# A change to a kernel

A Trainium2 kernel in raw Bass. Each change is traced through the code before it is run; then its result is given, and at the end why.

## The inputs

From the reference program:

~~~python
D_MODEL = 1024
BATCH = 1
SEQ = 256
DEPTH = 2
GRID_W = 64
CTX_LEN = 256
N_HEADS = 8
N_KV_HEADS = 2
HEAD_DIM = 128
Q_PER_KV = N_HEADS // N_KV_HEADS
ROPE_THETA = 10000.0
Q_BLOCK = 128
GLA_HEADS = 4
GLA_DK = D_MODEL // 2 // GLA_HEADS
GLA_DV = D_MODEL // GLA_HEADS
GLA_RANK = 16
GLA_TAU = 16.0
GLA_CHUNK = 64
CONV_CH = D_MODEL
CONV_WIDTH = 31
D_FF = -(-8 * D_MODEL // (3 * 256)) * 256
ALPHA = (2.0 * DEPTH) ** 0.25
BETA = (8.0 * DEPTH) ** -0.25
NORM_EPS = 1e-6
ATT_Q = N_HEADS * HEAD_DIM
ATT_KV = N_KV_HEADS * HEAD_DIM
GLA_K = GLA_HEADS * GLA_DK
GLA_V = GLA_HEADS * GLA_DV
N_BRANCH = 3
MEM_SPLITS = (ATT_KV, ATT_KV, GLA_K, GLA_V, 2 * GLA_RANK)
REST_SPLITS = (ATT_Q, GLA_K, GLA_V, 2 * CONV_CH, N_BRANCH * D_MODEL)
MEM_COLS = sum(MEM_SPLITS)
IN_COLS = MEM_COLS + sum(REST_SPLITS)
D_MIX = D_MODEL
N_MIXERS = 4
D_GROUP = D_MIX // N_MIXERS
MLA_HEADS = 4
MLA_Q_RANK = D_MODEL // 4
MLA_KV_RANK = D_MODEL // 8
MLA_NOPE = 64
MLA_ROPE = 32
CONV_WIDTH_2 = 3
def setup_inputs(seed=0):
    out = dict(first_inputs(seed))
    for name, value in second_inputs(seed + 1).items():
        if name != "x":
            out[name + "_2"] = value
    return out
def setup_inputs(seed=0):
    import zlib
    import numpy as np
    out = dict(_drawn_inputs(seed))
    spreads = {}
    factors = {'ctx': 4.276,
     'c_ctx': 3.286,
     'b_ada': 3.908,
     'q_norm': 38.585,
     'k_norm': 40.969,
     'gla_w_a2': 8.0,
     'gla_b_a': 5.518,
     'gla_norm': 58.639,
     'conv_b_dw': 8.0,
     'conv_ln_g': 35.425,
     'conv_ln_b': 30.262,
     'mla_q_norm_2': 3.652}
    for name, (base, spread) in spreads.items():
        noise = np.random.default_rng([zlib.crc32(name.encode()), seed]).standard_normal(out[name].shape)
        drawn = base * np.exp(spread * noise) if base else spread * noise
        out[name] = jnp.asarray(drawn.astype(out[name].dtype))
    for name, factor in factors.items():
        out[name] = (out[name] * factor).astype(out[name].dtype)
    return out
~~~

## The kernel

This version passes the check below. Parts that the changes do not touch are left out, as marked.

~~~python
import concourse.bass as bass
import numpy as np
from concourse import mybir
from concourse.alu_op_type import AluOpType as ALU
from contextlib import ExitStack
P = 128
D = 1024
KC = D // P
S = 256
QT = S // P
CTX, LAT = 0, 1
DEPTH = 2
EPS = 1e-6
ALPHA = (2.0 * DEPTH) ** 0.25
HEADS, KVH, DH = 8, 2, 128
GH, GDK, GDV, RANK, TAU = 4, 128, 256, 16, 16.0
TAPS = 31
PAD = TAPS // 2
FF = 2816
FC = FF // P
HALF = FC // 2
# ... lines 22 to 30 left out
TILES = 8
SLOTS = 3
ADA_COLS = 256
ADA_CHUNKS = ADA_COLS // P
ADA_GROUPS = 6 * D // ADA_COLS
ADA_LOADS = KC * ADA_CHUNKS // TILES
# ... lines 37 to 43 stand in the diff
                  ("conv_w", 8 * TAPS)):
    VEC1[_name] = sum(n for _, n in VEC1.values()), _n
N_VEC1 = sum(n for _, n in VEC1.values())
# ... lines 47 to 61 left out
GLR = 32 + RANK
# ... lines 63 to 67 left out
    def up(self, name, k=1):
        self.of[name] = self.of.get(name, 0) + k
        return self.of[name]
    def at(self, name):
        return self.of.get(name, 0)
def spread(units, steps):
    return [[u for k, u in enumerate(units) if k * steps // len(units) == j] for j in range(steps)]
def attention_fill(l, s):
    units = [("qg", c) for c in range(GH)] + [("glr", 0)] + [("vg", c) for c in range(GH)]
# ... lines 77 to 79 left out
def gla_fill(l, s):
    units = [("cy", c) for c in range(KC)]
    if s == LAT:
        units += [("r", c) for c in range(KC)]
    if l == 0:
        groups = [(0, g) for g in range(16, ADA_GROUPS)] + [(1, g) for g in range(4)] if s == CTX else [(1, g) for g in range(14, ADA_GROUPS)]
        units += [("ada", g) for g in groups]
# ... lines 87 to 94 stand in the diff
    U8 = mybir.dt.uint8
    ACT = mybir.ActivationFunctionType
    AXX = mybir.AxisListType.X
    with ExitStack() as ctx:
# ... lines 99 to 106 left out
        h_hi = sb("h_hi", [P, KC, S], F32R)
        h_lo = sb("h_lo", [P, KC, S], F32R)
# ... lines 109 to 141 left out
        Q = view(arena1, 0, HEADS, S)
        K = view(arena1, 2048, KVH, 2 * S)
        V = view(arena1, 3072, 2 * QT, KVH * DH)
        state = view(arena1, 4096, 2, GH, GDV)
        KG = view(arena1, 6144, GH, S)
# ... lines 147 to 149 left out
        CV = view(arena2, KC * (S + 2 * PAD), KC, S)
        W = CV
# ... lines 152 to 154 left out
        glr = view(arena2, pt_at + 8 * S, S)
        assert pt_at + 9 * S <= 8192
        Z = view(arena2, 0, 2 * GH, S)
        DL = view(arena2, 0, 2, GH, S)
        B = view(arena2, 2048, 2 * GH, S)
        A = view(arena2, 4096, GH, QT, S)
# ... lines 161 to 163 left out
        osq = view(arena2, 0, KC, S)
        hsq = view(arena1, 7168, KVH + HEADS, S)
# ... lines 166 to 200 left out
        aux = [ctx.enter_context(nc.psum_tensor(f"aux{i}", [P, 512], F32)) for i in range(4)]
# ... lines 202 to 220 left out
        sems = {name: sem(name) for name in NAMES}
        block = ctx.enter_context(nc.Block())
        class Place:
            def __init__(self):
                self.n = Tally()
# ... lines 226 to 231 stand in the diff
                    return base
                return self.turn * PER_HALF[name] + base
            def up(self, name, k=1):
                return self.value(name, self.n.up(name, k))
            def now(self, name):
                return self.value(name, self.n.at(name))
# ... lines 238 to 245 left out
            def leave(self):
                self.turn = None
                for name, k in PER_HALF.items():
                    if self.n.at(name) != self.start.get(name, 0):
                        assert self.n.at(name) - self.start.get(name, 0) == k, (name, self.n.at(name) - self.start.get(name, 0), k)
# ... lines 251 to 256 stand in the diff
            sp.dma_start(cvec[:, :, :], cvec_in).then_inc(sems["c_landed"], 16)
# ... lines 258 to 266 left out
            with sp.Fori(1, LOADS // SLOTS) as i:
                for s in range(SLOTS):
                    sp.wait_ge(sems["lo_ready"], i * SLOTS + (s + 1 - SLOTS))
# ... lines 270 to 275 left out
        def _(pool):
# ... lines 277 to 282 left out
        def _(pe):
            at = Place()
            n = at.n
            def weight(tiles=1):
                t = at.tile
                at.tile += tiles
                load, k = divmod(t, TILES)
                if k == 0:
                    pe.wait_ge(sems["lo_ready"], at.value("lo_ready", load + 1))
                cols = slice(k * P, (k + tiles) * P)
                return w_hi[:, load % SLOTS, cols], w_lo[:, load % SLOTS, cols], k == 0 and load > 0
            def used(mm, first):
                if first:
                    mm.then_inc(sems["w_used"], 1)
            def bank():
                c = n.up("lin_done")
                if c > 4:
                    pe.wait_ge(sems["lin_evac"], at.value("lin_evac", c - 4))
                return at.next_bank()
            def done(mm):
                mm.then_inc(sems["lin_done"], 1)
            def dense(hi, lo, ready=None, kcs=KC):
                o = bank()[:, 0:S]
                for k in range(kcs):
                    whi, wlo, first = weight()
                    if ready:
                        pe.wait_ge(sems[ready[0]], at.value(ready[0], ready[1] + k + 1))
                    used(pe.matmul(o, whi, hi[:, k, :], start=k == 0, stop=False), first)
# ... lines 311 to 316 stand in the diff
                    whi, wlo, first = weight(2)
                    for tt, o in enumerate(banks):
                        xhi, xlo = h_hi[:, k, tt * P:(tt + 1) * P], h_lo[:, k, tt * P:(tt + 1) * P]
# ... lines 320 to 326 left out
            def ada(group):
                o = bank()
                for k in range(KC):
                    whi, wlo, first = weight(ADA_CHUNKS)
# ... lines 331 to 336 left out
                pe.wait_ge(sems["lin_evac"], at.value("lin_evac", rows_moved))
                for c in range(ADA_CHUNKS):
                    mm = pe.matmul(o[:, 2 * c:2 * c + 2], mod_rows[:, b, c * P:(c + 1) * P], c1("pair")[0:4, :], start=True, stop=True)
# ... lines 340 to 346 stand in the diff
                elif kind == "vg":
                    token_major()
                elif kind == "glr":
                    o = bank()
                    for k in range(KC):
                        a = (l * KC + k) * GLR
                        pe.matmul(o[0:GLR, 0:S], wglr_hi[:, a:a + GLR], h_hi[:, k, :], start=k == 0, stop=False)
                        pe.matmul(o[0:GLR, 0:S], wglr_hi[:, a:a + GLR], h_lo[:, k, :], start=False, stop=False)
                        mm = pe.matmul(o[0:GLR, 0:S], wglr_lo[:, a:a + GLR], h_hi[:, k, :], start=False, stop=k == KC - 1)
                    done(mm)
                else:
                    ada(c)
# ... lines 359 to 437 left out
            def feed_forward(x):
                h0 = n.at("h_ready") - KC
                with pe.Fori(0, 2) as i:
# ... lines 441 to 448 stand in the diff
                        dense(s_hi, s_lo, ("s_ready", s0) if c == 0 else None, kcs=HALF)
                    n.up("r_ready", KC)
                    at.leave()
                for c in range(KC if x is not None else 0):
# ... lines 453 to 459 stand in the diff
                        d, h = divmod(2 * j + k, GH)
# ... lines 461 to 469 stand in the diff
                            unit(l, s, u)
                        pair = [aux[2 * (j % 2)], aux[2 * (j % 2) + 1]]
                        if j < STEPS - 1:
                            pe.wait_ge(sems["lev_ready"], at.up("lev_ready"))
                        if j >= 2:
                            pe.wait_ge(sems["a_copied"], at.value("a_copied", a0 + j - 1))
# ... lines 476 to 502 left out
                    pe.wait_ge(sems["lin_evac"], at.value("lin_evac", n.at("lin_done")))
# ... lines 504 to 526 left out
            for l in range(DEPTH):
                for s in (CTX, LAT):
                    full = l == 0 or s == LAT
                    x = X[:, :, s * S:(s + 1) * S]
                    ready = "h_ready", n.at("h_ready")
                    layernorm(x)
                    if l == 0 and s == CTX:
                        pe.wait_ge(sems["c_ready"], at.up("c_ready", 2))
                        for g in range(ADA_FIRST):
                            ada((0, g))
# ... lines 537 to 554 stand in the diff
                    for j in range(len(heads)):
                        if j >= 2:
                            pe.wait_ge(sems["qk_normed"], at.value("qk_normed", q0 + j - 1))
                        spread_row(aux[1 + j % 2][:, 0:S], heads[j][1]).then_inc(sems["spread_done"], 1)
                        if s == LAT and j >= 1:
                            rotate(heads, j - 1, q0, r0)
                    if s == LAT:
                        rotate(heads, len(heads) - 1, q0, r0)
                        n.up("qk_ready", len(heads))
                        pe.wait_ge(sems["qk_ready"], at.value("qk_ready", n.at("qk_ready")))
                    n.up("qk_normed", len(heads))
                    pe.wait_ge(sems["qk_normed"], at.value("qk_normed", n.at("qk_normed")))
                    if full:
# ... lines 568 to 580 left out
                        for c in range(KC):
                            dense(h_hi, h_lo)
                            dense(s_hi, s_lo)
                            if c == 3:
                                variance(osq)
# ... lines 586 to 594 stand in the diff
                        continue
                    pe.wait_ge(sems["sq_ready"], at.up("sq_ready"))
                    head_rows([("head256", c // 2, osq[:, c, :]) for c in range(KC)])
                    first = KC if s == CTX else 0
# ... lines 599 to 606 left out
                    ready = "s_ready", n.at("s_ready")
# ... lines 608 to 610 left out
                    ready = "h_ready", n.at("h_ready")
# ... lines 612 to 621 left out
            for l in range(DEPTH):
# ... lines 623 to 630 stand in the diff
                    if c == 3:
# ... lines 632 to 661 left out
                pe.wait_ge(sems["lin_evac"], at.value("lin_evac", n.at("lin_done")))
# ... lines 663 to 691 left out
                ready = "s_ready", n.at("s_ready")
# ... lines 693 to 701 left out
        def _(act):
            at = Place()
            n = at.n
            def split_to(load):
                while at.split < load:
                    m = at.split
                    at.split += 1
# ... lines 709 to 726 stand in the diff
            def root(b, rows=P, slot=0):
# ... lines 728 to 735 stand in the diff
                    n.up("sq_ready")
            def high_parts(shift=None):
                for c in range(KC):
                    act.wait_ge(sems["t_ready"], at.up("t_ready"))
                    act.activation(h_hi[:, c, :], W[:, c, :], ACT.Identity if shift else ACT.Copy,
                                                   bias=shift(c) if shift else 0.0).then_inc(sems["hi_part"], 1)
# ... lines 742 to 794 left out
            def attention(items, scale, p_tile, pt_tile, high, fill, run):
                def soft(j):
# ... lines 797 to 804 left out
                    for g in range(groups):
                        ins = act.activation(p_tile[:, j % 2, g * w:(g + 1) * w], src[:, g * w:(g + 1) * w], ACT.Exp,
# ... lines 807 to 814 left out
                def move_output(j):
                    groups, place, _, rows = items[j]
# ... lines 817 to 832 left out
            def ada(l, group):
                b = at.n.of.get("ada", 0) % 2
                at.n.up("ada")
                o = arrived(ADA_CHUNKS * KC)
                moved(act.activation(mod_rows[:, b, :], o[0:4, 0:ADA_COLS], ACT.Copy))
                o = arrived(0)
# ... lines 839 to 851 stand in the diff
                    buffered(c, "m_ready") if c else n.up("m_ready", KC)
                    moved(act.activation(y_buf[:, c % 2, :], o[:, 0:S], ACT.Copy))
                elif kind == "r":
                    moved(act.activation(rbuf[:, c, :], arrived()[:, 0:S], ACT.Copy))
# ... lines 856 to 862 stand in the diff
                    o = arrived(0)
                    for k in range(2):
                        ins = act.activation(Z[:, 2 * j + k, :], o[:, k * S:(k + 1) * S], ACT.Identity,
                                             bias=v1(l, "gla_b_a", 2 * j + k))
                    moved(ins)
# ... lines 868 to 878 stand in the diff
                            act.activation(DL[:, j % 2], DL[:, j % 2], ACT.Exp, scale=1.0 / TAU).then_inc(sems["lev_exp"], 1)
                            n.up("lev_exp")
                        for u in fill[j + 1]:
                            unit(l, u)
                act.wait_ge(sems["hat_diff"], at.up("hat_diff"))
                src = DL if s == CTX else B[:, :, :].rearrange("p (d h) t -> p d h t", d=2)
                act.activation(DL[:, :, :, :], src[:, :, :, :], ACT.Exp, scale=1.0 / TAU).then_inc(sems["hat_exp"], 1)
# ... lines 886 to 895 left out
                if full:
                    act.wait_ge(sems["m_ready"], at.value("m_ready", n.at("m_ready")))
                    for h in range(GH):
                        o = arrived(0)
                        moved(act.activation(Q[:, 2 * h:2 * h + 2, :], o[:, :].rearrange("p (c t) -> p c t", c=2), ACT.Copy))
            act.wait_ge(sems["c_landed"], 16)
# ... lines 902 to 908 stand in the diff
                act.wait_ge(sems["params"], PARAMS)
                act.activation(wglr_hi[:, :], wglr[:, :], ACT.Copy).then_inc(sems["glr_split"], 1)
            for l in range(DEPTH):
                for s in (CTX, LAT):
                    full = l == 0 or s == LAT
                    x = X[:, :, s * S:(s + 1) * S]
                    modulated(l, s, 0, first_modulation if l == 0 and s == CTX else None)
                    if full:
                        n.up("y_ready", KC)
                        for c in range(KC):
                            o = arrived()
                            moved(act.activation(YP[:, c, PAD:PAD + S], o[:, 0:S], ACT.Copy))
# ... lines 921 to 943 stand in the diff
                        else:
                            items = [(1, s_hi[:, h, qt * P:(qt + 1) * P], None, (0, P)) for h in range(HEADS) for qt in range(QT)]
                        attention(items, float(DH) ** -0.5, probs, probsT, True, spread(attention_fill(l, s), len(items)),
# ... lines 947 to 949 left out
                        for c in range(KC):
                            o = arrived()
                            buffered(c, "m_ready")
# ... lines 953 to 960 stand in the diff
                            act.wait_ge(sems["t_ready"], at.up("t_ready"))
                            act.activation(CV[:, c, :], CV[:, c, :], ACT.Silu, bias=v1(l, "conv_ln_b", c)).then_inc(sems["act_step"], 1)
                            n.up("act_step")
                        cv0 = n.at("act_step") - KC
                        for c in range(KC):
                            moved(act.activation(Q[:, c, :], arrived()[:, 0:S], ACT.Sigmoid))
                            act.wait_ge(sems["act_step"], cv0 + c + 1)
# ... lines 968 to 976 stand in the diff
                    act.wait_ge(sems["lin_evac"], n.at("lin_evac"))
                    act.activation(osq[:, :, :], Q[:, :, :], ACT.Square).then_inc(sems["sq_ready"], 1)
# ... lines 979 to 983 left out
                    act.wait_ge(sems["lin_evac"], n.at("lin_evac"))
# ... lines 985 to 1009 left out
            for l in range(DEPTH):
# ... lines 1011 to 1022 left out
                act.wait_ge(sems["lin_evac"], n.at("lin_evac"))
# ... lines 1024 to 1063 left out
                rms()
                high_parts()
                feed_forward(None)
                act.wait_ge(sems["r_ready"], n.at("r_ready"))
            rms()
        @block.vector
        def _(dve):
            at = Place()
            n = at.n
            def step(ins):
                ins.then_inc(sems["dve_step"], 1)
                dve.wait_ge(sems["dve_step"], at.up("dve_step"))
            def over(t, k):
                return t.unsqueeze(1).broadcast_to([t.shape[0], k, t.shape[1]])
            def inverse(b, rows=P, slot=0, name="dve_step"):
                dve.wait_ge(sems["std_ready"], at.up("std_ready"))
# ... lines 1080 to 1088 stand in the diff
                dve.wait_ge(sems["mean_done"], at.up("mean_done"))
                for p in range(0, KC, 2):
                    dve.tensor_tensor(dst[:, p:p + 2, :], src[:, p:p + 2, :], over(aux[0][:, 0:S], 2), ALU.subtract).then_inc(sems["xc_ready"], 1)
                    n.up("xc_ready")
            def scale_chunk(src, g, c):
                dve.scalar_tensor_tensor(W[:, c, :], src[:, c, :], g(c), rstd[:, :], ALU.mult, ALU.mult).then_inc(sems["t_ready"], 1)
                n.up("t_ready")
            def low_part(c, shift):
                dve.wait_ge(sems["hi_part"], at.up("hi_part"))
                hi = h_hi[:, c, :].bitcast(F32)
                if shift:
                    dve.scalar_tensor_tensor(h_lo[:, c, :], W[:, c, :], shift(c), hi, ALU.add, ALU.subtract).then_inc(sems["h_ready"], 1)
                    n.up("h_ready")
                else:
                    dve.tensor_tensor(h_lo[:, c, :], W[:, c, :], hi, ALU.subtract).then_inc(sems["h_ready"], 1)
# ... lines 1104 to 1115 left out
                dve.wait_ge(sems["xc_ready"], at.now("xc_ready"))
# ... lines 1117 to 1120 left out
                dve.wait_ge(sems["xc_ready"], at.now("xc_ready"))
# ... lines 1122 to 1138 left out
                    dve.wait_ge(sems["lin_evac"], at.up("lin_evac"))
# ... lines 1140 to 1146 left out
                        dve.wait_ge(sems["lin_evac"], at.up("lin_evac", 2))
# ... lines 1148 to 1155 left out
            CONV_PIECES, PIECE = KC // 2 * PARTS, (TAPS - 1) // PARTS
# ... lines 1157 to 1175 left out
            def attention(items, scale, p_tile, high, fill, run):
                def top(j):
                    groups, bias, sink, qk_scale, _ = items[j]
                    dve.wait_ge(sems["s_done"], at.up("s_done"))
                    st = small[:, j % 2, :]
                    src = aux[j % 2][:, :]
                    if scale is None:
                        src = w2["scores"][:, j % 2, :]
                        step(dve.scalar_tensor_tensor(src, aux[j % 2][:, :], qk_scale, bias, ALU.mult, ALU.add))
                    step(dve.reduce_max(st[:, 0:groups], src.rearrange("p (g k) -> p g k", g=groups), AXX))
                    if sink is not None:
                        dve.tensor_scalar(st[:, 2:2 + groups], st[:, 0:groups], sink, -1.0, ALU.max, ALU.mult).then_inc(sems["nb_ready"], 1)
                        n.up("nb_ready")
                    else:
                        dve.tensor_scalar(st[:, 2:2 + groups], st[:, 0:groups], -1.0 if scale is None else -scale, None, ALU.mult).then_inc(sems["nb_ready"], 1)
                        n.up("nb_ready")
                def normalise(j):
                    groups, _, sink, _, _ = items[j]
# ... lines 1194 to 1199 left out
                    for g in range(groups):
                        p = p_tile[:, j % 2, g * w:(g + 1) * w]
                        ins = dve.tensor_scalar(p, p, st[:, 6 + g:7 + g], None, ALU.mult)
                    ins.then_inc(sems["pn_ready"], 1)
                    n.up("pn_ready")
                def low(j):
                    groups, _, _, _, (hi, lo) = items[j]
                    dve.wait_ge(sems["o_hi"], at.up("o_hi"))
# ... lines 1208 to 1216 stand in the diff
                        low(j - 2)
# ... lines 1218 to 1222 left out
            def modulation():
                for l, g, chunk in pending:
                    dve.wait_ge(sems["lin_evac"], chunk)
# ... lines 1226 to 1231 left out
            def unit(l, u, y0=None):
                kind, c = u
                if kind == "conv":
                    convolve(l, c, y0)
                elif kind == "cy":
                    dve.wait_ge(sems["lin_evac"], at.up("lin_evac"))
                    merge_chunk(c, Q[:, c, :])
                else:
                    n.up("lin_evac", 2 if kind in ("vg", "ada") else 1)
# ... lines 1241 to 1251 stand in the diff
                            src, dst = src[:, ::-1], dst[:, ::-1]
                        ins = dve.tensor_tensor_scan(dst, src, src, 0.0, ALU.add, ALU.bypass)
                step(ins)
                if full:
# ... lines 1256 to 1276 left out
                    def decay(j):
# ... lines 1278 to 1283 left out
                        dve.tensor_tensor(dr, dr, qr if d == 0 else kr, ALU.mult).then_inc(sems["lev_ready"], 1)
                        n.up("lev_ready")
                    def place(j):
                        pair = [aux[2 * (j % 2)], aux[2 * (j % 2) + 1]]
                        dve.wait_ge(sems["gram_done"], g0 + j + 1)
                        if j < 2:
                            kt, qs = (0, P) if j == 0 else (1, 0)
                            dve.tensor_copy(A[:, :, kt, qs:qs + P], pair[0][:, :].rearrange("p (h q) -> p h q", h=GH)).then_inc(sems["a_copied"], 1)
                            n.up("a_copied")
                            return
                        dve.wait_ge(sems["a_copied"], at.now("a_copied"))
                        for kt in range(QT):
                            ins = dve.copy_predicated(A[:, :, kt, kt * P:(kt + 1) * P], over(masks[:, j - 2, :], GH),
# ... lines 1297 to 1304 stand in the diff
                        if j < STEPS - 1:
# ... lines 1306 to 1316 stand in the diff
                        b = B[:, d * GH:(d + 1) * GH, :]
                        ins = dve.tensor_tensor(DL[:, d], b[:, :, a:a + 1].broadcast_to([P, GH, S]), b, ALU.subtract)
                    ins.then_inc(sems["hat_diff"], 1)
                    n.up("hat_diff")
                else:
                    dve.tensor_copy(small[:, 0, 15:16], B[:, 0, 0:1]).then_inc(sems["hat_diff"], 1)
# ... lines 1323 to 1325 left out
                for d in range(2):
                    ins = dve.tensor_tensor(DL[:, d], DL[:, d], t, ALU.mult)
                ins.then_inc(sems["hat_ready"], 1)
# ... lines 1329 to 1332 left out
            dve.tensor_tensor(c_hl[:, :, 2:4], cvec[:, :, :], c_hl[:, :, 0:2].bitcast(F32), ALU.subtract).then_inc(sems["c_ready"], 1)
            n.up("c_ready")
            def first_modulation():
# ... lines 1336 to 1341 left out
                dve.tensor_tensor(wglr_lo[:, :], wglr[:, :], wglr_hi[:, :].bitcast(F32), ALU.subtract).then_inc(sems["glr_split"], 1)
            for l in range(DEPTH):
                for s in (CTX, LAT):
                    full = l == 0 or s == LAT
                    x = X[:, :, s * S:(s + 1) * S]
                    modulated(l, x, s, 0, 8, first_modulation if l == 0 and s == CTX else None)
                    if full:
# ... lines 1349 to 1351 left out
                        for c in range(KC):
                            dve.wait_ge(sems["lin_evac"], at.up("lin_evac", 2))
                            y = YP[:, c, PAD:PAD + S]
                            dve.tensor_tensor(y, y, gate_buf[:, c % 2, :], ALU.mult).then_inc(sems["y_ready"], 1)
                            n.up("y_ready")
# ... lines 1357 to 1366 stand in the diff
                    base = n.at("qk_normed")
                    def normed(j):
                        t, name = heads[j]
                        dve.wait_ge(sems["spread_done"], at.up("spread_done"))
                        dve.scalar_tensor_tensor(t, t, v1(l, name), aux[1 + j % 2][:, 0:S], ALU.mult, ALU.mult).then_inc(sems["qk_normed"], 1)
                        n.up("qk_normed")
                    def rotated(j):
                        t, _ = heads[j]
# ... lines 1375 to 1378 left out
                        dve.tensor_tensor(t, t, tmp[:, :], ALU.add).then_inc(sems["qk_ready"], 1)
                        n.up("qk_ready")
                        dve.wait_ge(sems["qk_ready"], at.now("qk_ready"))
                    for j in range(len(heads)):
                        normed(j)
                        if s == LAT and j >= 1:
# ... lines 1385 to 1391 stand in the diff
                        else:
                            items = [(1, None, None, None, (s_hi[:, h, qt * P:(qt + 1) * P], s_lo[:, h, qt * P:(qt + 1) * P]))
                                     for h in range(HEADS) for qt in range(QT)]
                        fill = spread(attention_fill(l, s), len(items))
                        pieces = spread([("conv", p) for p in range(piece, CONV_PIECES)], len(items))
                        attention(items, float(DH) ** -0.5, probs, True, [f + p for f, p in zip(fill, pieces)], lambda u: unit(l, u, y0))
                        dve.wait_ge(sems["dve_step"], at.now("dve_step"))
                        dve.tensor_copy(small[:, 0, 15:16], CV[:, 0, 0:1]).then_inc(sems["conv_done"], 1)
                        modulation()
                        centre(CV, CV)
                        for c in range(KC):
                            dve.wait_ge(sems["lin_evac"], at.up("lin_evac", 2))
                            merge_chunk(c, gate_buf[:, c % 2, :], first=True)
                            if c == 3:
                                inverse(aux[1])
                                dve.wait_ge(sems["xc_ready"], at.now("xc_ready"))
                                for k in range(KC):
                                    scale_chunk(CV, lambda k: v1(l, "conv_ln_g", k), k)
                        n.up("lin_evac", KC)
                        for c in range(KC):
# ... lines 1412 to 1419 stand in the diff
                    inverse(aux[0], ROWS, name="row_ready")
# ... lines 1421 to 1434 left out
                    for c in range(KC):
                        dve.wait_ge(sems["lin_evac"], at.up("lin_evac"))
# ... lines 1437 to 1462 left out
                dve.wait_ge(sems["lin_evac"], at.up("lin_evac", 9))
# ... lines 1464 to 1476 left out
                dve.wait_ge(sems["lin_evac"], at.up("lin_evac", 4))
# ... lines 1478 to 1486 left out
                dve.wait_ge(sems["lin_evac"], at.up("lin_evac", 3 + 2 * MH + 2))
# ... lines 1488 to 1547 left out
        k, v, kg, vg, _, q, qg, r, ca, cg, g_att, g_gla, g_conv = np.split(
            w["w_in"], np.cumsum([256, 256, 512, 1024, 32, 1024, 512, 1024, 1024, 1024, 1024, 1024]), axis=1)
        chunks = {"qg": tiles(qg), "cy": tiles(w["w_conv_o"]), "r": tiles(r), "glr": np.zeros((1, 0, P, P), np.float32),
                  "vg": [token_tiles(vg[:, j * 2 * P:(j + 1) * 2 * P]) for j in range(GH)]}
        def unit(kind, c):
            return ada[c[0]][c[1]] if kind == "ada" else chunks[kind][c]
        for s in (CTX, LAT):
            if l == DEPTH - 1 and s == CTX:
                parts += [tiles(k), token_tiles(v), tiles(kg)] + chunks["vg"]
# ... lines 1557 to 1565 left out
    cq, ckv, kr, gb, gc, uc, up, qs, ks, vs = np.split(
        w["w_in"], np.cumsum([256, 128, 32, 256, 256, 256, 256, 256, 128]), axis=1)
# ... lines 1568 to 1634 left out
        glr = np.zeros((D, GLR), np.float32)
# ... lines 1636 to 1678 left out
~~~

## The check

Each version is built for the chip and then run in the instruction-level simulator with its race detector on. The run must end, and the outputs must be finite and agree with the reference within bounds. A version can fail by a data race, a semaphore race, a deadlock, NaN or inf, wrong values, a read of memory that it has not written, or a refusal by the build. The simulator fills memory that was never written with NaN and refuses most reads of bytes that still belong to an earlier tile.

## Change 1, to the kernel above

~~~diff
--- before.py
+++ after.py
@@ -37,7 +37,7 @@
 ADA_FIRST = 2 * D // ADA_COLS
 PASS_LOADS = 16 + 2 + 8 + 2 + 8 + 4 + 4 + 3 * 16 + 8 + 8 + 3 * FC
 USED = DEPTH * ADA_GROUPS * ADA_LOADS + 3 * PASS_LOADS + (2 + 2 + 8 + 4) + DEPTH * (16 + 8 + 3 * FC)
-LOADS = -(-(USED + 2) // SLOTS) * SLOTS
+LOADS = -(-(USED + SLOTS) // SLOTS) * SLOTS
 VEC1 = {}
 for _name, _n in (("b_ada", 48), ("q_norm", 1), ("k_norm", 1), ("gla_b_a", 8), ("gla_norm", 2), ("conv_b", 8),
                   ("conv_ln_g", 8), ("conv_ln_b", 8), ("ln1_g", 8), ("ln1_b", 8), ("ln2_g", 8), ("ln2_b", 8),
@@ -87,8 +87,10 @@
     return units
 STEPS = 2 * len(LEVELS) + 1
 def gla_steps(l, s):
+    if l == DEPTH - 1 and s == CTX:
+        return [[("kg", 2), ("kg", 3)] + [("vg", c) for c in range(GH)]]
     units = gla_fill(l, s)
-    return [units[:3]] + spread(units[3:], STEPS)
+    return [units[:5]] + spread(units[5:], STEPS)
 def program(nc, stream, xt_in, cvec_in, vec1_in, vec2_in, glr_in, a2_in, const1_in, const2_in, small2_in, mask_in, out):
     F32 = mybir.dt.float32
     F32R = mybir.dt.float32r
@@ -226,6 +228,7 @@
                 self.tile = 0
                 self.bank = 0
                 self.split = 0
+                self.tile_done = 0
                 self.turn = None
             def value(self, name, base):
                 if self.turn is None or not PER_HALF.get(name):
@@ -251,6 +254,7 @@
                         self.n.up(name, k)
                 self.split += self.split - self.first[1]
                 self.tile += self.tile - self.first[0]
+                self.tile_done = self.tile
         PARAMS = 16 * 5
         @block.sync
         def _(sp):
@@ -311,6 +315,19 @@
                     pe.matmul(o, whi, lo[:, k, :], start=False, stop=False)
                     mm = pe.matmul(o, wlo, hi[:, k, :], start=False, stop=k == kcs - 1)
                 done(mm)
+            def dense_together(chunks, ready):
+                banks, start = [bank() for _ in range(chunks)], at.tile
+                for k in range(KC):
+                    pe.wait_ge(sems[ready[0]], at.value(ready[0], ready[1] + k + 1))
+                    for c, o in enumerate(banks):
+                        at.tile = start + c * KC + k
+                        whi, wlo, first = weight()
+                        mm = pe.matmul(o[:, 0:S], whi, h_hi[:, k, :], start=k == 0, stop=False)
+                        used(mm, first if c == 0 else k == KC - 1)
+                        pe.matmul(o[:, 0:S], whi, h_lo[:, k, :], start=False, stop=False)
+                        mm = pe.matmul(o[:, 0:S], wlo, h_hi[:, k, :], start=False, stop=k == KC - 1)
+                        if k == KC - 1:
+                            done(mm)
             def token_major():
                 banks = [bank(), bank()]
                 for k in range(KC):
@@ -340,7 +357,7 @@
                 done(mm)
             def unit(l, s, u):
                 kind, c = u
-                if kind in ("qg", "r"):
+                if kind in ("qg", "kg", "r"):
                     dense(h_hi, h_lo)
                 elif kind == "cy":
                     dense(s_hi, s_lo, ("s_ready", n.at("s_ready") - KC))
@@ -441,8 +458,9 @@
                     at.enter(i)
                     pe.wait_ge(sems["lin_evac"], at.value("lin_evac", n.at("lin_done")))
                     at.bank = 0
-                    for c in range(2 * HALF):
-                        dense(h_hi, h_lo, ("h_ready", h0) if c == 0 else None)
+                    dense_together(3, ("h_ready", h0))
+                    for c in range(3, 2 * HALF):
+                        dense(h_hi, h_lo)
                     s0 = n.at("s_ready")
                     n.up("s_ready", HALF)
                     for c in range(KC):
@@ -453,7 +471,7 @@
                     pe.wait_ge(sems["r_ready"], n.at("r_ready") - KC + c + 1)
                     mean_chunk(x, c)
             def gla(l, s, full):
-                fill = gla_steps(l, s) if full else None
+                fill = gla_steps(l, s)
                 for j in range(4):
                     o = bank()
                     for k in range(2):
@@ -461,9 +479,9 @@
                         mm = pe.matmul(o[:, k * S:(k + 1) * S], wa2[32 * d:32 * d + RANK, l, h * GDK:(h + 1) * GDK],
                                        glr[32 * d:32 * d + RANK, :], start=True, stop=True)
                     done(mm)
+                for u in fill[0]:
+                    unit(l, s, u)
                 if full:
-                    for u in fill[0]:
-                        unit(l, s, u)
                     a0 = n.at("a_copied")
                     for j in range(STEPS):
                         for u in fill[j + 1]:
@@ -537,18 +555,20 @@
                         pe.wait_ge(sems["glr_split"], at.up("glr_split", 2))
                     n.up("h_ready", KC)
                     if full:
-                        for c in range(2 * KC):
-                            dense(h_hi, h_lo, ready if c == 0 else None)
-                    for c in range(KVH):
-                        dense(h_hi, h_lo, ready if c == 0 else None)
-                    if full:
-                        for c in range(HEADS):
+                        dense_together(3, ready)
+                        for c in range(3, 2 * KC):
                             dense(h_hi, h_lo)
+                        for c in range(KVH + HEADS):
+                            dense(h_hi, h_lo)
+                    else:
+                        dense_together(KVH, ready)
                     token_major()
+                    if not full:
+                        unit(l, s, ("glr", 0))
                     heads = [(K[:, c, s * S:(s + 1) * S], c) for c in range(KVH)] + [(Q[:, c, :], KVH + c) for c in range(HEADS) if full]
                     pe.wait_ge(sems["sq_ready"], at.up("sq_ready"))
                     head_rows([("head128", c, hsq[:, c, :]) for _, c in heads])
-                    for c in range(GH):
+                    for c in range(GH if full else 2):
                         dense(h_hi, h_lo)
                     pe.wait_ge(sems["row_ready"], at.up("row_ready"))
                     q0, r0 = n.at("qk_normed"), n.at("qk_ready")
@@ -586,9 +606,6 @@
                         for c in range(KC):
                             dense(h_hi, h_lo)
                         n.up("s_ready", KC)
-                    else:
-                        for u in [("glr", 0)] + [("vg", c) for c in range(GH)]:
-                            unit(l, s, u)
                     pe.wait_ge(sems["lin_evac"], at.value("lin_evac", n.at("lin_done")))
                     gla(l, s, full)
                     if not full:
@@ -623,8 +640,7 @@
                 variance(M)
                 ready = "h_ready", n.at("h_ready")
                 n.up("h_ready", KC)
-                for c in range(3):
-                    dense(h_hi, h_lo, ready if c == 0 else None)
+                dense_together(3, ready)
                 dense(h_hi, h_lo)
                 for c in range(12):
                     dense(h_hi, h_lo)
@@ -709,18 +725,20 @@
                     slot, turn = m % SLOTS, m // SLOTS
                     add = 16 * (turn + 1)
                     act.wait_ge(landed[slot], add if at.turn is None else at.turn * (16 * HALF) + add)
-                    if m >= SLOTS:
+                    if m - SLOTS >= at.tile_done // TILES:
                         act.wait_ge(sems["w_used"], at.value("w_used", m - SLOTS + 1))
                     act.activation(w_hi[:, slot, :], w_raw[:, slot, :], ACT.Copy).then_inc(sems["hi_ready"], 1)
             def arrived(tiles=KC):
                 at.tile += tiles
                 if tiles:
-                    split_to((at.tile - 1) // TILES + 3)
+                    split_to((at.tile - 1) // TILES + SLOTS)
                 act.wait_ge(sems["lin_done"], at.up("lin_done"))
+                at.tile_done = at.tile
                 n.up("lin_evac")
                 return at.next_bank()
             def moved(ins):
                 ins.then_inc(sems["lin_evac"], 1)
+                split_to(at.tile // TILES + SLOTS)
             def step(ins):
                 ins.then_inc(sems["act_step"], 1)
                 act.wait_ge(sems["act_step"], n.up("act_step"))
@@ -728,8 +746,8 @@
                 act.wait_ge(sems["var_done"], at.up("var_done"))
                 act.activation(std[0:rows, slot, :], b[0:rows, 0:S], ACT.Sqrt, bias=EPS).then_inc(sems["std_ready"], 1)
                 n.up("std_ready")
-            def squares(src, dst, ready=None):
-                for p in range(0, KC, 2):
+            def squares(src, dst, ready=None, pieces=range(0, KC, 2)):
+                for p in pieces:
                     if ready:
                         act.wait_ge(sems[ready], at.up(ready))
                     act.activation(dst[:, p:p + 2, :], src[:, p:p + 2, :], ACT.Square).then_inc(sems["sq_ready"], 1)
@@ -839,13 +857,15 @@
                 moved(act.activation(mod[:, l, ADA_CHUNKS * group:ADA_CHUNKS * (group + 1), :], o[:, 0:2 * ADA_CHUNKS].rearrange("p (c s) -> p c s", s=2), ACT.Copy))
             def unit(l, u):
                 kind, c = u
-                if kind == "qg":
+                if kind == "kg":
+                    moved(act.activation(KG[:, c, :], arrived()[:, 0:S], ACT.Copy))
+                elif kind == "qg":
                     moved(act.activation(QG[:, c, :], arrived()[:, 0:S], ACT.Copy, scale=float(GDK) ** -0.5))
                 elif kind == "glr":
                     moved(act.activation(glr[0:GLR, :], arrived(0)[0:GLR, 0:S], ACT.Copy))
                 elif kind == "vg":
                     for tt in range(QT):
-                        o = arrived(0 if tt else 2 * KC)
+                        o = arrived()
                         moved(act.activation(VG[:, tt, 2 * P * c:2 * P * (c + 1)], o[:, 0:2 * P], ACT.Copy))
                 elif kind == "cy":
                     o = arrived()
@@ -856,7 +876,7 @@
                 else:
                     ada(*c)
             def gla(l, s, full):
-                fill = gla_steps(l, s) if full else None
+                fill = gla_steps(l, s)
                 if full:
                     act.wait_ge(sems["s_ready"], at.value("s_ready", n.at("s_ready")))
                 for j in range(4):
@@ -868,11 +888,12 @@
                 act.wait_ge(sems["lin_evac"], n.at("lin_evac"))
                 step(act.activation(B[:, :, :], Z[:, :, :], ACT.Abs))
                 step(act.activation(B[:, :, :], B[:, :, :], ACT.Exp, scale=-1.0))
-                act.activation(B[:, :, :], B[:, :, :], ACT.Ln, bias=1.0).then_inc(sems["ln_ready"], 1)
-                n.up("ln_ready")
+                for d in range(2):
+                    act.activation(B[:, d * GH:(d + 1) * GH, :], B[:, d * GH:(d + 1) * GH, :], ACT.Ln, bias=1.0).then_inc(sems["ln_ready"], 1)
+                n.up("ln_ready", 2)
+                for u in fill[0]:
+                    unit(l, u)
                 if full:
-                    for u in fill[0]:
-                        unit(l, u)
                     for j in range(STEPS):
                         if j < STEPS - 1:
                             act.wait_ge(sems["diff_ready"], at.up("diff_ready"))
@@ -902,7 +923,7 @@
             step(act.activation(cvec[:, :, :], cvec[:, :, :], ACT.Silu))
             act.activation(c_hl[:, :, 0:2], cvec[:, :, :], ACT.Copy).then_inc(sems["c_ready"], 1)
             n.up("c_ready")
-            split_to(2)
+            split_to(SLOTS)
             def first_modulation():
                 for g in range(ADA_FIRST):
                     ada(0, g)
@@ -921,23 +942,21 @@
                             o = arrived()
                             buffered(c, "y_ready")
                             moved(act.activation(gate_buf[:, c % 2, :], o[:, 0:S], ACT.Sigmoid))
-                    for c in range(KVH):
-                        moved(act.activation(K[:, c, s * S:(s + 1) * S], arrived()[:, 0:S], ACT.Copy))
-                    if full:
-                        for c in range(HEADS):
-                            moved(act.activation(Q[:, c, :], arrived()[:, 0:S], ACT.Copy))
-                    for tt in range(QT):
-                        o = arrived(0 if tt else 2 * KC)
-                        moved(act.activation(V[:, s * QT + tt, :], o[:, 0:KVH * DH], ACT.Copy))
-                    act.wait_ge(sems["lin_evac"], n.at("lin_evac"))
-                    ins = act.activation(hsq[:, 0:KVH, :], K[:, :, s * S:(s + 1) * S], ACT.Square)
-                    if full:
-                        ins = act.activation(hsq[:, KVH:, :], Q[:, :, :], ACT.Square)
+                    heads = [K[:, c, s * S:(s + 1) * S] for c in range(KVH)] + [Q[:, c, :] for c in range(HEADS) if full]
+                    for c, t in enumerate(heads):
+                        moved(act.activation(t, arrived()[:, 0:S], ACT.Copy))
+                        act.wait_ge(sems["lin_evac"], at.now("lin_evac"))
+                        ins = act.activation(hsq[:, c, :], t, ACT.Square)
                     ins.then_inc(sems["sq_ready"], 1)
                     n.up("sq_ready")
+                    for tt in range(QT):
+                        o = arrived()
+                        moved(act.activation(V[:, s * QT + tt, :], o[:, 0:KVH * DH], ACT.Copy))
+                    if not full:
+                        unit(l, ("glr", 0))
                     root(aux[0], ROWS)
-                    for c in range(GH):
-                        moved(act.activation(KG[:, c, :], arrived()[:, 0:S], ACT.Copy))
+                    for c in range(GH if full else 2):
+                        unit(l, ("kg", c))
                     if full:
                         if s == CTX:
                             items = [(QT, s_hi[:, h, :], None, (0, P)) for h in range(HEADS)]
@@ -953,8 +972,8 @@
                             moved(act.activation(gate_buf[:, c % 2, :], o[:, 0:S], ACT.Sigmoid))
                             o = arrived()
                             moved(act.activation(y_buf[:, c % 2, :], o[:, 0:S], ACT.Copy))
-                            if c == 0:
-                                squares(CV, osq, "xc_ready")
+                            if c < 2:
+                                squares(CV, osq, "xc_ready", range(4 * c, 4 * c + 4, 2))
                             if c == 3:
                                 root(aux[1])
                         for c in range(KC):
@@ -968,9 +987,6 @@
                             act.activation(s_hi[:, c, :], CV[:, c, :], ACT.Copy).then_inc(sems["cv32_ready"], 1)
                             n.up("cv32_ready")
                         n.up("s_ready", KC)
-                    else:
-                        for u in [("glr", 0)] + [("vg", c) for c in range(GH)]:
-                            unit(l, u)
                     gla(l, s, full)
                     if not full:
                         continue
@@ -1080,9 +1096,8 @@
                 r, t, v = rstd[0:rows, :], tmp[0:rows, :], b[0:rows, 0:S]
                 step(dve.reciprocal(r, std[0:rows, slot, :]))
                 step(dve.scalar_tensor_tensor(t, v, EPS, r, ALU.add, ALU.mult))
-                step(dve.tensor_tensor(t, t, r, ALU.mult))
-                step(dve.tensor_scalar(t, t, -0.5, 1.5, ALU.mult, ALU.add))
-                dve.tensor_tensor(r, r, t, ALU.mult).then_inc(sems[name], 1)
+                step(dve.scalar_tensor_tensor(t, t, -0.5, r, ALU.mult, ALU.mult))
+                dve.scalar_tensor_tensor(r, t, 1.5, r, ALU.add, ALU.mult).then_inc(sems[name], 1)
                 n.up(name)
                 dve.wait_ge(sems[name], at.now(name))
             def centre(src, dst):
@@ -1208,9 +1223,9 @@
                     dve.tensor_tensor(lo, aux[3][:, 0:groups * P], hi.bitcast(F32), ALU.subtract).then_inc(sems["o_ready"], 1)
                     n.up("o_ready")
                 for j in range(len(items)):
+                    top(j)
                     if j >= 1:
                         normalise(j - 1)
-                    top(j)
                     for u in fill[j]:
                         run(u)
                     if high and j >= 2:
@@ -1241,11 +1256,12 @@
                     if kind == "ada":
                         pending.append((c[0], c[1], n.at("lin_evac")))
             def gla(l, s, full):
-                fill = gla_steps(l, s) if full else None
+                fill = gla_steps(l, s)
                 dve.wait_ge(sems["lin_evac"], at.up("lin_evac", 4))
-                dve.wait_ge(sems["ln_ready"], at.up("ln_ready"))
-                step(dve.scalar_tensor_tensor(Z[:, :, :], Z[:, :, :], 0.0, B[:, :, :], ALU.min, ALU.subtract))
                 for d in range(2):
+                    dve.wait_ge(sems["ln_ready"], at.up("ln_ready"))
+                    zd = Z[:, d * GH:(d + 1) * GH, :]
+                    step(dve.scalar_tensor_tensor(zd, zd, 0.0, B[:, d * GH:(d + 1) * GH, :], ALU.min, ALU.subtract))
                     for h in range(GH):
                         src, dst = Z[:, d * GH + h, :], B[:, d * GH + h, :]
                         if d == 1:
@@ -1297,8 +1313,6 @@
                                                       pair[kt][:, :].rearrange("p (h q) -> p h q", h=GH))
                         ins.then_inc(sems["a_copied"], 1)
                         n.up("a_copied")
-                    for u in fill[0]:
-                        unit(l, u)
                     for j in range(STEPS):
                         if j >= 1:
                             decay(j - 1)
@@ -1306,11 +1320,16 @@
                             differences(j)
                         if j >= 2:
                             place(j - 2)
-                        for u in fill[j + 1]:
+                        for u in fill[j]:
                             unit(l, u)
+                    for u in fill[STEPS]:
+                        unit(l, u)
                     place(STEPS - 2)
                     place(STEPS - 1)
                     n.up("gram_done", STEPS)
+                else:
+                    for u in fill[0]:
+                        unit(l, u)
                 if s == CTX:
                     for d in range(2):
                         a = S - 1 if d == 0 else 0
@@ -1357,10 +1376,10 @@
                             for _ in range(1 + c % 2 if c else 0):
                                 convolve(l, piece, y0)
                                 piece += 1
-                        for _ in range(6):
+                        for _ in range(3):
                             convolve(l, piece, y0)
                             piece += 1
-                    n.up("lin_evac", KVH + (HEADS if full else 0) + QT)
+                    n.up("lin_evac", KVH + QT + (HEADS if full else 1))
                     inverse(aux[0], ROWS, name="row_ready")
                     heads = [(K[:, c, s * S:(s + 1) * S], "k_norm") for c in range(KVH)]
                     heads += [(Q[:, c, :], "q_norm") for c in range(HEADS) if full]
@@ -1385,7 +1404,7 @@
                             rotated(j - 1)
                     if s == LAT:
                         rotated(len(heads) - 1)
-                    n.up("lin_evac", GH)
+                    n.up("lin_evac", GH if full else 2)
                     if full:
                         if s == CTX:
                             items = [(QT, None, None, None, (s_hi[:, h, :], s_lo[:, h, :])) for h in range(HEADS)]
@@ -1412,8 +1431,6 @@
                             dve.wait_ge(sems["cv32_ready"], at.up("cv32_ready"))
                             dve.tensor_tensor(s_lo[:, c, :], CV[:, c, :], s_hi[:, c, :].bitcast(F32), ALU.subtract).then_inc(sems["s_ready"], 1)
                             n.up("s_ready")
-                    else:
-                        n.up("lin_evac", 1 + 2 * GH)
                     gla(l, s, full)
                     if not full:
                         continue
~~~

### Trace

1. The hunks, in order.
- `LOADS`: the padding rises from 2 to SLOTS.
- `gla_steps`: a list for (l=1, CTX); the head of the fill grows from 3 to 5 units.
- `Place`: gains `tile_done`, set also in `leave`.
- PE: `dense_together` for 3 or KVH chunks; `kg` becomes a unit; the last CTX pass runs glr early and defers kg 2, 3 and vg into `gla`.
- ACT: the `w_used` wait is skipped on `tile_done`; `moved` prefetches; token-major arrivals count 8 tiles each; `hsq` is squared per head; `squares` is cut in two; Ln is cut in two.
- DVE: a shorter Newton step, `top` before `normalise`, Ln halves, fills one step later, 3 convolve pieces instead of 6, new `lin_evac` counts.

2. Load counts. ADA_GROUPS = 24 and ADA_LOADS = 2 give 96. PASS_LOADS = 174, times 3 = 522. Adding 16 and 2·90 = 180 gives USED = 814. LOADS goes from 816 to 819. After the last tile, `arrived` asks for 813 + 3 = 816 splits and `moved` for 814 + 3 = 817. Both fit in 819. SP's last trip is i = 272 and waits `lo_ready` for 814, 815 and 816, which 817 splits can supply. The Pool body that makes `lo_ready` is left out. If its bound is LOADS, it would want 819 `hi_ready` increments; this stays an open risk, since neither its bound nor any tail split inside the omitted part of `feed_forward` is printed.

3. Does the final prefetch wait for an increment that never comes? PE signals `w_used` once for each load after the first, so the total is 813. Split m = 816 would want 814. The test `m - SLOTS >= at.tile_done // TILES` is 813 >= 814, false, so no wait is emitted. For m = 0, 1, 2 at `split_to(SLOTS)`, m - 3 is negative and the wait is skipped as well.

4. Is the skip safe? `tile_done = at.tile` is set after the `lin_done` wait. With t/8 loads consumed, `moved` splits up to m = t/8 + 2, whose slot held load t/8 - 1. `done` sits on the last matmul that reads the chunk, and the Trainium skill (TensorE page) states that matmuls start and complete in program order. That load has been read. For ada, 16 tiles ask for loads s to s+3; m = s+3 compares s with the old `tile_done // 8` = s, so it waits for `w_used` s+1, which PE gives on entering load s+1.

5. `dense_together(3)`, start = 8s. At k=0, c=0, 1, 2 touch tiles 8s, 8s+8 and 8s+16, each with k == 0 in `weight`, so three `lo_ready` waits: s+1, s+2, s+3. All three loads must be resident before any `lin_done`. ACT's first `arrived` asks `split_to(s + 3)`, which is loads up to s+2; that closes the deadlock question. Releases: c=0, k=0 frees s-1; c=1, k=7 frees s, whose last reads preceded it; c=2, k=7 frees s+1; the next load frees s+2. `at.tile` ends at 8s+24. Three successive banks of four are open, and each `bank()` waits for the evacuation of chunk c-4, which was finished by PE earlier. Each output has its own bank, so no `start` clears another group's bits. For KVH=2 the same sequence ends at 8s+16.

6. Token-major. PE consumes two loads before either `lin_done`. At tt=0 ACT asks for loads through s+2, covering s and s+1, and then records only load s as done. At tt=1 it records s+1. Both records are true.

7. Fori halves. A half uses 22·8 + 8·11 = 264 tiles = 33 loads, 11 per slot, which agrees with `at.turn * (16 * HALF)`. With `moved` before the loop and at its end, the split delta is 33. Most ACT bodies of `feed_forward` are left out; the printed helper is consistent with them only through this count.

8. Last CTX pass order. Host parts are k, v, kg, vg; glr uses no stream tile. PE runs K, V, glr, kg 0-1, the four Z banks, kg 2-3, vg. ACT runs the same sequence. DVE counts KVH + QT + 1 = 5, then 2, then 4 for Z, then 1+1+4·2 = 10. PE's total up to vg is 2+2+1+2+4+2+8 = 21, and DVE's 5+2+4+10 = 21 agrees.

9. Who guards KG 2-3 and VG, now written inside `gla`? ACT evacuates them before `act.wait_ge(sems["hat_diff"]...)` and the Exp that increments `hat_exp`. ScalarE is a strict FIFO by the Trainium skill's TensorE page, and that later instruction is behind the evacuations. DVE's `hat_ready` follows; the exact waits between are in omitted lines. `hat_diff` itself needs only B, so no cycle arises.

10. Per-head squares. `moved` is followed by `act.wait_ge(sems["lin_evac"], at.now("lin_evac"))`, so the square reads landed data. One `sq_ready` on the last square matches PE's one `at.up`. `hsq` starts at arena1 7168, while KG is 6144 to 7167 and V ends at 4095, so they are disjoint.

11. `squares` in halves: c=0 takes p=0, 2 and c=1 takes p=4, 6; four `xc_ready` increments from `centre` precede DVE's merge loop. Both halves come before `root(aux[1])` at c=3, and PE's variance also stands at c=3.

12. Ln halves. ACT writes B[0:4] then B[4:8], two increments. DVE waits once per d and scans only its own half, while ACT may be writing the other. The tally goes up by 2 on ACT and 2 on DVE.

13. Fill delay on DVE. ACT iteration j waits `diff_ready` j, does Exp j, then fill[j+1]. DVE iteration j does decay j-1, differences j, place j-2, fill[j]. An ACT `cy` in fill[j+1] may need DVE to merge one two chunks earlier; DVE gets there after decay j (Exp j is already issued) and place j-1, whose gram PE issues before its fill[j+1]. No cycle is found. In fill[0], `cy` 2 needs merge 0; DVE gets there after `differences(0)`, as both Ln increments precede ACT's fill. fill[STEPS] is run after the loop.

14. Attention. `top(j)` writes `small[:, j % 2]`; `normalise(j-2)` was issued in trip j-1 behind its wait on `p_ready`, so ACT has finished reading the columns that `top(j)` writes. Whether PE's scores for j precede its wait on `pn_ready` j-1 lies in omitted lines.

15. Newton: t = (v+e)r, then -0.5·t·r, then (t+1.5)·r, the old value. Each in-place operation has `step` between, and the final `wait_ge` remains. Convolve: `range(piece, CONV_PIECES)` takes up the three deferred pieces.

16. Weighing. No printed line gives a failure. The riskiest new access is ACT overwriting `w_hi` without a `w_used` wait, closed by `act.wait_ge(sems["lin_done"], ...)` before `at.tile_done = at.tile`. The main doubt is a hang at the end over LOADS = 819 against 817 splits, in the omitted Pool loop. The forecast is a pass, with a deadlock as the leading alternative.

Verdict before the run: it passes the check (chance of passing: 57 in 100).

### Result

The version deadlocked.

~~~text
DeadlockException: Deadlock detected!
simulate(): machine quiescent with 6 timeline(s) still parked — deadlock:
  The program has branches, so an instruction said to be still to come may never run.
  Core 0: PL is stuck at I-117 (TensorTensor, kernel.py:284): hi_ready (Sem103) is 817 and must be >= 818. Everything found on this core that adds to it has run; ACT I-24186 (Activation, kernel.py:730) is the last in program order.
  Core 0: SP is stuck at I-31340 (EventSemaphore, just after kernel.py:277): barrier_Pool_Activation_PE_DVE_SP_release (Sem97) is 0 and must be >= 1. PL I-31343 (EventSemaphore) would add 4, but comes 8 instructions after I-117, where PL is stuck.
  Core 0: DVE is stuck at I-31338 (EventSemaphore, just after kernel.py:1543): barrier_Pool_Activation_PE_DVE_SP_release (Sem97) is 0 and must be >= 1. PL I-31343 (EventSemaphore) would add 4, but comes 8 instructions after I-117, where PL is stuck.
  Core 0: PE is stuck at I-31336 (EventSemaphore, just after kernel.py:384): barrier_Pool_Activation_PE_DVE_SP_release (Sem97) is 0 and must be >= 1. PL I-31343 (EventSemaphore) would add 4, but comes 8 instructions after I-117, where PL is stuck.
  Core 0: ACT is stuck at I-31334 (EventSemaphore, just after kernel.py:747): barrier_Pool_Activation_PE_DVE_SP_release (Sem97) is 0 and must be >= 1. PL I-31343 (EventSemaphore) would add 4, but comes 8 instructions after I-117, where PL is stuck.
~~~

## Trying a fix

Steps 2 and 16 named it: `PL` stops at I-117 with `hi_ready` 817, needing 818, because `LOADS` is 819. `ACT` must split 817 and 818 after its last loop, without waiting for `w_used` 815 and 816: only 813 come, and loads 814 and 815 are never multiplied.

~~~diff
--- before.py
+++ after.py
@@ -726,5 +726,5 @@
                     add = 16 * (turn + 1)
                     act.wait_ge(landed[slot], add if at.turn is None else at.turn * (16 * HALF) + add)
-                    if m - SLOTS >= at.tile_done // TILES:
+                    if at.tile_done // TILES <= m - SLOTS < USED:
                         act.wait_ge(sems["w_used"], at.value("w_used", m - SLOTS + 1))
                     act.activation(w_hi[:, slot, :], w_raw[:, slot, :], ACT.Copy).then_inc(sems["hi_ready"], 1)
@@ -1083,4 +1083,5 @@
                 act.wait_ge(sems["r_ready"], n.at("r_ready"))
             rms()
+            split_to(LOADS)
         @block.vector
         def _(dve):
~~~

`hi_ready` reaches 819, one per padded load. Splits 817 and 818 wait on `landed`; SP issues those loads only after `lo_ready` 815 and 816, so Pool has finished with the old `w_hi` slots, and PE never reads loads 814 and 815. The prefetch depth stays. The remaining risk is a wrong value that the deadlock hid, or a left-out line that depends on the tail; both look small, since every other engine had reached the final barrier. Chance of passing: 88 in 100.

The patched version passed the check.

The run confirms that the two tail splits let Pool finish and that no later fault was hidden. It was not run on a chip. The patch cures the fault and keeps `LOADS`, the prefetch depth and the three-bank `dense_together`. It costs two conversions of padding. That Pool's loop runs to `LOADS`, and that its `lo_ready` follows its reads of `w_hi`, both rest on left-out lines. The two hunks were not tested apart. A smaller `LOADS` with a shallower request in `moved` would be another place to mend.

## Why change 1 failed

The rule is that a wait above the total of all increments never ends. It comes from code arithmetic and the message. The Trainium skill's page on debugging hangs lists unsatisfiable semaphore waits as a cause, so a chip would hang too (not run).

Before the change an equality protected these lines: the furthest request in `arrived`, `(at.tile - 1) // TILES + 3`, came to 813 + 3 = 816, exactly the old `LOADS`.

The trace in hindsight. Step 2 had the right numbers and tested them the wrong way round: "Both fit in 819". It took `LOADS` as a ceiling on splits. For a stage that consumes `hi_ready` it is a quota, so 817 against 819 leaves two short.

Step 2 then called this an open risk, and step 16 ranked it the main doubt but still forecast a pass. Step 3 asked only whether ACT's prefetch waits in vain and did not ask who waits for ACT.

Printed evidence pointed to the fault. Under the old padding the same sum gives 816 splits for 816 loads, an exact match that the first hunk breaks. SP's `sp.Fori(1, LOADS // SLOTS)` walks the stream in whole turns of `SLOTS` up to `LOADS`, and 817 is not a multiple of three. A Pool stage shaped like it would not finish at 817. Step 16's "No printed line gives a failure" passed over this.

The deciding counts in steps 3, 7 and 8 hold: 813 `w_used`, 33 loads per half and 21 evacuations up to vg in the last CTX pass. The three-bank `dense_together` that step 5 cleared stands unaltered in the patched version, which passed.

To carry over. When a change alters the padding of a load stream, how far a stage prefetches, or any other count on one side of a semaphore, compute each stage's final total and require every producer to reach its consumer's last wait, not merely to stay under the padded length.
